# A change to a kernel

A Trainium2 kernel in raw Bass. Each change is traced through the code before it is run; then its result is given, and at the end why.

## The inputs

From the reference program:

~~~python
D_MODEL = 1024
BATCH = 1
SEQ = 256
DEPTH = 2
N_HEADS = 16
HEAD_DIM = D_MODEL // N_HEADS
D_FF = ((8 * D_MODEL // 3 + 127) // 128) * 128
CONV_WIDTH = 3
CHUNK = 64
Q_BLOCK = 128
N_A_LAYERS = DEPTH // 2
N_B_LAYERS = DEPTH - N_A_LAYERS
RMS_EPS = 1e-6
FORGET_BIAS = 3.0
N_MIXERS = 2
N_ATTN_LAYERS = (DEPTH + 1) // 2
N_REC_LAYERS = DEPTH // 2
HEAD_DIM_2 = 64
N_HEADS_2 = D_MODEL // HEAD_DIM_2
N_KV_HEADS = 2
GROUP = N_HEADS_2 // N_KV_HEADS
ATTN_WIDTH = N_HEADS_2 * HEAD_DIM_2
KV_WIDTH = N_KV_HEADS * HEAD_DIM_2
ATTN_IN = 2 * ATTN_WIDTH + 2 * KV_WIDTH
WINDOW = 128
ATTN_BLOCK = 128
ROPE_THETA = 500000.0
ROPE_DIM = HEAD_DIM_2 // 4
REC_HEADS = 8
REC_KEY_DIM = 128
REC_VALUE_DIM = D_MODEL // REC_HEADS
FORGET_DIM = REC_HEADS * REC_KEY_DIM
REC_WIDTH = REC_HEADS * REC_VALUE_DIM
REC_IN = 2 * FORGET_DIM + 2 * REC_WIDTH
REC_CHUNK = 32
NORM_EPS = 1e-6
_drawn_inputs = setup_inputs
def setup_inputs(seed=0):
    out = dict(first_inputs(seed))
    for name, value in second_inputs(seed + 1).items():
        if name != "x":
            out[name + "_2"] = value
    return out
def setup_inputs(seed=0):
    import zlib
    import numpy as np
    out = dict(_drawn_inputs(seed))
    spreads = {}
    factors = {'pre_norm_w_2': 3.141,
     'post_norm_w_2': 4.831,
     'attn_sinks_2': 5.254,
     'rec_lb_logits_2': 2.802,
     'rec_gnorm_w_2': 27.207,
     'attn_b_out_2': 8.0}
    for name, (base, spread) in spreads.items():
        noise = np.random.default_rng([zlib.crc32(name.encode()), seed]).standard_normal(out[name].shape)
        drawn = base * np.exp(spread * noise) if base else spread * noise
        out[name] = __import__('jax').numpy.asarray(drawn.astype(out[name].dtype))
    for name, factor in factors.items():
        out[name] = (out[name] * factor).astype(out[name].dtype)
    return out
~~~

## The kernel

This version passes the check below. Parts that the changes do not touch are left out, as marked.

~~~python
from contextlib import ExitStack
import numpy as np
import concourse.bass as bass
from concourse import mybir
F32 = mybir.dt.float32
F32R = mybir.dt.float32r
BF16 = mybir.dt.bfloat16
I32 = mybir.dt.int32
I8 = mybir.dt.int8
ALU = mybir.AluOpType
ACT = mybir.ActivationFunctionType
AX = mybir.AxisListType
P = 128
D = 1024
T = 256
TT = T // P
KT = D // P
# ... lines 18 to 20 left out
FF = 2816
NJ = FF // 256
# ... lines 23 to 27 left out
ROPE_HALF = 8
# ... lines 29 to 61 left out
def build(nc, stream, pvec, post_g, x_in, wf, bf, b_in, b_out, sinks, gnorm, pos, out):
    with ExitStack() as ctx:
# ... lines 64 to 71 left out
        xT_hi, xT_lo = xT[:, :, 0, :], xT[:, :, 1, :]
        oT_hi = sb("oT_hi", [P, KT, T], F32R)
# ... lines 74 to 82 left out
        ident = sb("ident", [P, P])
# ... lines 84 to 100 left out
        ang = sb("ang", [P, 4, TT, ROPE_HALF])
        cosin = sb("cosin", [P, 2, TT, ROPE_HALF])
# ... lines 103 to 112 left out
        psC = ctx.enter_context(nc.psum_tensor("psC", [P, 4, 512], F32))
        psD = ctx.enter_context(nc.psum_tensor("psD", [P, 4, 512], F32))
# ... lines 115 to 120 left out
        half_lo = sem("half_lo")
        first_x = sem("first_x")
        first_rows = sem("first_rows")
        last_rows_new = sem("last_rows_new")
        hi_done = sem("hi_done")
        lo_done = sem("lo_done")
        unit_done = sem("unit_done")
# ... lines 128 to 156 left out
        kv_hi_done = sem("kv_hi_done")
        kv_lo_done = sem("kv_lo_done")
        rows_done = sem("rows_done")
        xT_turned = sem("xT_turned")
        xT_hi_done = sem("xT_hi_done")
        xT_lo_done = sem("xT_lo_done")
        h_new = sem("h_new")
# ... lines 164 to 167 left out
        rope = {n: sem(f"rope_{n}") for n in ("arg", "sin", "applied", "turned", "copied")}
        gate = {n: sem(f"gate_{n}") for n in ("z", "tanh", "made")}
        ffn = [{n: sem(f"ffn{i}_{n}") for n in ("upper", "lower", "added", "scaled", "centre", "tap1", "gate", "up", "gelu", "g", "g_hi", "g_lo")} for i in range(2)]
        rec = {n: sem(f"rec_{n}") for n in ("bound", "bounds", "sigmoid", "silu", "cleared", "ready", "decayed", "total", "level", "cross", "crossed",
# ... lines 172 to 226 left out
        def col(name, i=0, n=1):
            return pv[:, PV[name] + i:PV[name] + i + n]
# ... lines 229 to 236 left out
        def squares(n, tt, c):
            steps_ = post_steps(n // 2) if n % 2 else post_steps(1)
            return 2 * TT * n + steps_.index((tt, c)) + 1
# ... lines 240 to 247 left out
            return psD[:, 2 * tt + c, :]
        def xpart(n, b):
# ... lines 250 to 255 stand in the diff
            return ap.rearrange("p (b t) -> p b t", t=P)
        def diagonal(ap):
# ... lines 258 to 265 left out
        def _(sp):
            def quarter(q):
                cols = slice(512 * q, 512 * q + 512)
                sp.dma_start(raw[:, 0, cols], stream[0, :, cols]).then_inc(quarter_loaded[q], 16)
# ... lines 270 to 276 left out
            def load(u, slot):
                sp.wait_ge(lo_done, u - RAW + 1)
# ... lines 279 to 285 left out
            for tt in range(TT):
                for c in range(2):
# ... lines 288 to 290 left out
                    sp.wait_ge(h_new, 2 * TT * 5 + 2 * tt + c + 1)
                    cols = slice(768 if (tt, c) == (1, 1) else 512 * c, 512 * c + 512)
                    sp.dma_start(out[0, tt * P:tt * P + P, cols], h[:, tt, cols]).then_inc(stored, 16)
            sp.wait_ge(stored, 16 * (2 * TT + 1))
        @block.gpsimd
        def _(pool):
            nc.gpsimd.memset(ident[:, :], 0.0).then_inc(pool_step, 1)
# ... lines 298 to 346 left out
            for dst, src in ((wf_sb[:, :, 0:H], wf), (wf_sb[:, :, 32:F2], wf), (bf_sb[0:H, :], bf), (bf_sb[32:F2, :], bf),
                             (sink_bc[:, :], sinks.partition_broadcast(P)), (gn_bc[:, :], gnorm.partition_broadcast(P))):
                pool.dma_start(dst, src).then_inc(small_loaded, 16)
            pool.dma_start(gbc[:, :], post_g[0].partition_broadcast(P)).then_inc(gbc_loaded, 16)
            pool.dma_start(pv[:, PV["conv"]:NPV], pvec[:, PV["conv"]:NPV]).then_inc(conv_loaded, 16)
            def next_gain(i):
                pool.wait_ge(h_new, 2 * TT * i)
# ... lines 354 to 383 left out
        def _(act):
# ... lines 385 to 389 left out
            nsplit = [0]
            def split_hi(u, slot, raw_slot, loads, peeled):
# ... lines 392 to 394 left out
                nc.scalar.activation(w_hi[:, slot, :], raw[:, raw_slot, :], ACT.Copy).then_inc(hi_done, 1)
            def split_to(n):
                for u in range(nsplit[0], min(n, NU)):
                    split_hi(u, u % HL, u % RAW, whole_loads(u), True)
                nsplit[0] = max(nsplit[0], min(n, NU))
            def split_quarter(u, q):
                cols = slice(512 * q, 512 * q + 512)
# ... lines 402 to 409 left out
            def split_half(u, i):
                cols = slice(1024 * i, 1024 * i + 1024)
                if i == 0:
                    assert u == nsplit[0]
                    act.wait_ge(raw_loaded[u % RAW], 16 * whole_loads(u))
                    act.wait_ge(unit_done, u - HL + 1)
                nc.scalar.activation(w_hi[:, u % HL, cols], raw[:, u % RAW, cols], ACT.Copy).then_inc(hi_done if i else half_hi, 1)
                if i:
                    nsplit[0] = u + 1
            def early_quarter(u, q):
                cols = slice(512 * q, 512 * q + 512)
                if u < EARLY:
                    act.wait_ge(quarter_loaded[4 * u + q], 16)
                elif q == 0:
                    act.wait_ge(raw_loaded[u % RAW], 16 * whole_loads(u))
                nc.scalar.activation(w_hi[:, u, cols], raw[:, u, cols], ACT.Copy).then_inc(hi_done if q == 3 else quarter_hi, 1)
                nsplit[0] = u + 1
            def mean_square(n, tt, c, src, junk):
                nc.scalar.activation(junk, src, ACT.Square, scale=D ** -0.5,
# ... lines 429 to 431 left out
            def pre(n, gain):
# ... lines 433 to 442 stand in the diff
                    ins.then_inc(xT_hi_done, 1)
                    if n == 0:
                        early_quarter(0, b)
                    if n in SECOND and b in (1, 2):
                        split_half(SECOND[n], b - 1)
            def pre_square(n, tt, c):
                if n == 0:
                    act.wait_ge(x_loaded[tt], 16)
                else:
                    act.wait_ge(h_new, 2 * TT * (n - 1) + 2 * tt + c + 1)
                nc.scalar.activation(junk(tt, c), h[:, tt, 512 * c:512 * c + 512], ACT.Square, scale=D ** -0.5,
                                     accum_out=st[:, 2 * n, c, tt:tt + 1]).then_inc(norm_ss, 1)
            def pre_squares(n, tt):
# ... lines 456 to 464 stand in the diff
                    act.wait_ge(*rows_wait(i, tt, c))
# ... lines 466 to 468 left out
            def evac(name, c, dst, n):
                chunk_wait(name, c)
                act.wait_ge(row_scale, TT * n + 2)
                nc.scalar.activation(dst, bank(E0[name] + c, 1), ACT.Copy, scale=st[:, 2 * n, 4, 1:2]).then_inc(chunk_freed_s, 1)
            def conv_ffn(layer):
# ... lines 474 to 481 stand in the diff
                        act.wait_ge(f["scaled"], 2 * j + g + 1)
                        for a in range(2):
                            at = PV["conv"] + layer * 176 + (2 * j + a) * 8 + g * 4
                            ins = nc.scalar.activation(cv[:, par, g, a, :], xs[:, g, a, :], ACT.Identity,
                                                       scale=pv[:, bass.ds(at + 2, 1)], bias=pv[:, bass.ds(at + 3, 1)])
                        ins.then_inc(f["centre"], 1)
                def lower(j, up_done):
                    for g in range(2):
# ... lines 490 to 494 left out
                        nc.scalar.activation(x_low[:, g], psC[:, at:at + 2, T:2 * T], ACT.Copy).then_inc(f["lower"], 1)
# ... lines 496 to 499 left out
                def gate_hi(j, par, peeled):
# ... lines 501 to 503 left out
                    nc.scalar.activation(gT_hi[:, par].rearrange("p a t -> p (a t)"), gf, ACT.Copy).then_inc(f["g_hi"], 1)
                def chunk(j):
# ... lines 506 to 515 left out
                    if j < NJ - 1:
                        split_to(u0 + 3 * j + 5)
# ... lines 518 to 523 stand in the diff
                        def split(k):
                            first = u0 + 3 * (3 + par) + k
# ... lines 526 to 533 left out
                nsplit[0] = u0 + 3 * (NJ - 2) + 2
                for j in (NJ - 2, NJ - 1):
                    chunk(j)
            def stick():
# ... lines 538 to 552 left out
                def out_hi(p):
                    act.wait_ge(s["out"], p + 1)
                    nc.scalar.activation(oT_hi[:, p, :], psD[:, 2 * (p % 2), 0:T], ACT.Copy).then_inc(s["ohi"], 1)
                def values_evac(g):
# ... lines 557 to 559 left out
                    for tt in range(TT):
                        ins = nc.scalar.activation(vt[:, tt, 256 * g:256 * g + 256], bank(e, 0)[:, 256 * tt:256 * tt + 256], ACT.Copy,
                                                   scale=st[:, 0, 4, tt:tt + 1])
# ... lines 563 to 590 left out
            def probs_turned(w, p):
# ... lines 592 to 595 left out
                nc.scalar.activation(pair_pT[w][p % 2], psD[:, 2 * (p % 2):2 * (p % 2) + 2, 0:384], ACT.Copy).then_inc(s["pT"], 1)
            def fox():
                s = sm[0]
                u0 = U0["fox_kv"]
                def out_hi(p):
                    act.wait_ge(s["out"], p + 1)
                    nc.scalar.activation(oT_hi[:, p, :], psD[:, 2 * (p % 2), 0:T], ACT.Copy).then_inc(s["ohi"], 1)
                def values_evac(g):
# ... lines 604 to 606 left out
                    for tt in range(TT):
                        ins = nc.scalar.activation(vt[:, tt, 256 * g:256 * g + 256], bank(e, 0)[:, 256 * tt:256 * tt + 256], ACT.Copy,
                                                   scale=st[:, 4, 4, tt:tt + 1])
# ... lines 610 to 621 left out
            def window():
                s = sm[1]
                u0 = U0["at_z"]
                def gate_tanh(i):
# ... lines 626 to 628 left out
                    for a in range(2):
                        nc.scalar.activation(gate_th[:, a, :], zT[:, 2 * i + a, :], ACT.Tanh, bias=half_bz[:, 2 * i + a:2 * i + a + 1],
                                             scale=0.5)
# ... lines 632 to 635 left out
                def out_hi(p):
                    act.wait_ge(s["gated"], p + 1)
                    nc.scalar.activation(oT_hi[:, p, :], gated_t[:, p % 2, :], ACT.Copy).then_inc(s["ohi"], 1)
# ... lines 639 to 669 left out
            nc.scalar.activation(neg_tri_r[:, :], neg_tri[:, :], ACT.Copy).then_inc(consts_act, 1)
            act.wait_ge(ones_made, 1)
            nc.scalar.activation(neg_ones_r[:, :], neg_ones[:, :], ACT.Copy).then_inc(consts_act, 1)
# ... lines 673 to 694 left out
            nc.scalar.activation(wf_hi, wf_sb, ACT.Copy).then_inc(consts_act, 1)
            act.wait_ge(consts_pool, N_CONSTS)
            nc.scalar.activation(sel_r, sel, ACT.Copy).then_inc(forget["sel"], 1)
# ... lines 698 to 719 left out
            nc.scalar.activation(bout, bout_row, ACT.Copy, scale=-1.0).then_inc(bias_split, 1)
# ... lines 721 to 730 left out
            nc.scalar.activation(lbv[:, 2, :], lbv[:, 0, :], ACT.Sigmoid, scale=-1.0).then_inc(rec["bounds"], 1)
            def sigmoids(c):
# ... lines 733 to 735 left out
                nc.scalar.activation(kk[:, half], LV[:, half], ACT.Sigmoid, scale=-1.0).then_inc(rec["sigmoid"], 1)
# ... lines 737 to 759 left out
            nc.scalar.activation(sc_cross, cross_banks.rearrange("p b n -> p (b n)"), ACT.Copy).then_inc(rec["crossed"], 1)
# ... lines 761 to 765 left out
            def out_hi(b):
                for tt in range(TT):
                    act.wait_ge(rec["turned"], 2 * b + tt + 1)
                    nc.scalar.activation(oT_hi[:, 4 * b:4 * b + 4, tt * P:tt * P + P], blocks4(turned_bank(tt, b)),
                                         ACT.Copy).then_inc(rec["ohi"], 1)
# ... lines 771 to 784 left out
        def _(dve):
# ... lines 786 to 793 left out
            nsplit = [0]
            def split_lo(u, slot, raw_slot):
                dve.wait_ge(hi_done, u + 1)
                V.tensor_tensor(w_lo[:, slot, :], raw[:, raw_slot, :], w_hi[:, slot, :].bitcast(F32),
                                ALU.subtract).then_inc(lo_done, 1)
            def split_to(n):
                for u in range(nsplit[0], min(n, NU)):
                    split_lo(u, u % HL, u % RAW)
                nsplit[0] = max(nsplit[0], min(n, NU))
            def split_quarter(u, q):
                cols = slice(512 * q, 512 * q + 512)
                if q == 0:
                    assert u == nsplit[0]
                    dve.wait_ge(hi_done, u + 1)
                ins = V.tensor_tensor(w_lo[:, u % HL, cols], raw[:, u % RAW, cols], w_hi[:, u % HL, cols].bitcast(F32), ALU.subtract)
                if q == 3:
                    ins.then_inc(lo_done, 1)
# ... lines 811 to 820 stand in the diff
                if i:
                    nsplit[0] = u + 1
            def early_quarter(u, q):
                cols = slice(512 * q, 512 * q + 512)
# ... lines 825 to 828 left out
                V.tensor_tensor(w_lo[:, u, cols], raw[:, u, cols], w_hi[:, u, cols].bitcast(F32),
                                ALU.subtract).then_inc(lo_done if q == 3 else quarter_lo, 1)
                nsplit[0] = u + 1
            def half_mean(n, tt):
                at = slice(tt, tt + 1)
                dve.wait_ge(norm_ss, squares(n, tt, 0))
                V.tensor_scalar(st[:, n, 2, at], st[:, n, 0, at], EPS, None, ALU.add).then_inc(norm_half, 1)
            def row_mean(n, tt):
                at = slice(tt, tt + 1)
# ... lines 838 to 840 left out
            def pre(n, gain):
                for b in range(4):
                    if n in SECOND and b == 2:
                        pre_means(n)
# ... lines 845 to 851 stand in the diff
                        early_quarter(0, b)
                    if n in SECOND and b in (1, 2):
                        split_half(SECOND[n], b - 1)
            def pre_means(n):
                stats = st[:, 2 * n]
                dve.wait_ge(norm_ss, squares(2 * n, 1, 1))
                V.scalar_tensor_tensor(stats[:, 3, :], stats[:, 0, :], EPS, stats[:, 1, :], ALU.add, ALU.add).then_inc(pre_mean, 1)
            def pre_diagonals(n):
# ... lines 860 to 862 left out
                for tt in range(TT):
                    V.tensor_scalar(scale_diag[:, tt * P:tt * P + P], ident[:, :], st[:, 2 * n, 4, tt:tt + 1], None,
# ... lines 865 to 868 left out
            def post(i):
                n = 2 * i + 1
                dve.wait_ge(gbc_loaded, 16 * (i + 1))
                def gain(tt, c):
                    cols = slice(512 * c, 512 * c + 512)
                    dve.wait_ge(norm_ss, squares(n, tt, c))
                    V.tensor_tensor(hn[:, tt, cols], o_bank(i, tt, c), gbc[:, cols], ALU.mult).then_inc(norm_gain, 1)
                def update(tt, c):
                    cols = slice(512 * c, 512 * c + 512)
                    dve.wait_ge(norm_gain, 2 * TT * i + 2 * tt + c + 1)
                    dve.wait_ge(norm_scale, TT * i + tt + 1)
                    V.scalar_tensor_tensor(h[:, tt, cols], hn[:, tt, cols], st[:, n, 4, tt:tt + 1], h[:, tt, cols], ALU.mult,
                                           ALU.add).then_inc(h_new, 1)
# ... lines 882 to 884 left out
                gain(0, 1)
                update(0, 0)
                update(0, 1)
                if i != 4:
                    gain(1, 0)
                half_mean(n, 1)
                row_mean(n, 1)
                if i == 4:
                    gain(1, 0)
                gain(1, 1)
# ... lines 895 to 902 stand in the diff
                else:
                    update(1, 0)
                    dve.wait_ge(norm_gain, 2 * TT * i + 4)
                    for lo, hi, signal in ((512, 768, last_rows_new), (768, 1024, h_new)):
                        V.scalar_tensor_tensor(h[:, 1, lo:hi], hn[:, 1, lo:hi], st[:, n, 4, 1:2], h[:, 1, lo:hi], ALU.mult,
                                               ALU.add).then_inc(signal, 1)
# ... lines 909 to 916 left out
            def evac_features(name, c, dst, scale=None, signal=None, first=0):
                chunk_wait(name, c)
                for b in range(2):
                    k = 4 * (c - first) + 2 * b
                    src, out_ = along(bank(E0[name] + c, b)), dst[:, k:k + 2, :]
# ... lines 922 to 925 left out
                    if signal is not None and b == 0:
                        ins.then_inc(signal, 1)
                ins.then_inc(chunk_freed_v, 1)
                if signal is not None:
                    dve.wait_ge(chunk_freed_v, V_FREED[E0[name] + c])
                    V.memset(st[:, 0, 3, :], 0.0).then_inc(signal, 1)
# ... lines 932 to 1001 left out
            def stick():
# ... lines 1003 to 1020 left out
                    V.tensor_tensor(st_klo[p], part, st_khi[p].bitcast(F32), ALU.subtract).then_inc(s["split"], 1)
                def out_lo(p):
# ... lines 1023 to 1028 stand in the diff
                    split_to(u0 + 3 * g + 5)
                    keep(2 * g)
# ... lines 1031 to 1053 left out
            def normalize(w, p):
                s = sm[w]
                pair = slice(2 * p, 2 * p + 2)
# ... lines 1057 to 1062 left out
                    ins = V.tensor_tensor(part, part, bc(rsum[:, w, pair, q], b - a), ALU.mult)
                ins.then_inc(s["norm"], 1)
# ... lines 1065 to 1071 stand in the diff
                dve.wait_ge(unit_done, U0["fox_kv"] + 2 * g + 1)
                V.tensor_tensor(kT[:, 2 * g:2 * g + 2, :], along(bank(E0["fox_kv"] + 2 * g, 0)), row_bc, ALU.mult).then_inc(chunk_freed_v, 1)
            def fox():
                s = sm[0]
                u0 = U0["fox_kv"]
                def out_lo(p):
                    dve.wait_ge(s["ohi"], p + 1)
                    V.tensor_tensor(oT_lo[:, p, :], psD[:, 2 * (p % 2), 0:T], oT_hi[:, p, :].bitcast(F32), ALU.subtract).then_inc(s["olo"], 1)
# ... lines 1080 to 1101 left out
            def keys_and_values():
                e = E0["at_kv"]
                dve.wait_ge(unit_done, U0["at_kv"] + 1)
                for tt in range(TT):
                    kv, r = bank(e, tt), st[:, 8, 4, tt:tt + 1]
# ... lines 1107 to 1111 left out
                dve.wait_ge(rope["sin"], 1)
# ... lines 1113 to 1115 left out
                V.tensor_copy(kdup[:, :, :, 1, :], keys).then_inc(rope["applied"], 1)
# ... lines 1117 to 1122 left out
            def rotate_queries(c):
                dve.wait_ge(chunk_freed_v, V_FREED[E0["at_q"] + c])
                rope_rows(8 * c, 8, 4 + 16 * c).then_inc(rope["applied"], 1)
            def copy_turned(c):
                dve.wait_ge(rope["turned"], c + 1)
                for b in range(2):
                    src = psD[:, b, :] if c == 0 else psC[:, 2 * b + 1, :]
# ... lines 1130 to 1133 left out
                ins.then_inc(rope["copied"], 1)
            def window():
# ... lines 1136 to 1151 left out
                def out_lo(p):
                    dve.wait_ge(s["ohi"], p + 1)
                    V.tensor_tensor(oT_lo[:, p, :], gated_t[:, p % 2, :], oT_hi[:, p, :].bitcast(F32), ALU.subtract).then_inc(s["olo"], 1)
# ... lines 1155 to 1205 left out
            def rope_angles():
# ... lines 1207 to 1214 left out
                settle(V.tensor_scalar(ang[:, 1, :, :], ang[:, 1, :, :], MAGIC, None, ALU.subtract))
# ... lines 1216 to 1219 left out
                for piece in (c1, c2, c3):
                    settle(V.scalar_tensor_tensor(ang[:, 0, :, :], ang[:, 1, :, :], -piece, ang[:, 0, :, :], ALU.mult, ALU.add))
                settle(V.tensor_scalar(ang[:, 2, :, :], ang[:, 0, :, :], 3.1415925, -3.1415925, ALU.min, ALU.max))
                settle(magnitude(ang[:, 1, :, :], ang[:, 2, :, :]))
                V.tensor_scalar(ang[:, 3, :, :], ang[:, 1, :, :], -1.0, float(np.float32(np.pi / 2)), ALU.mult,
                                ALU.add).then_inc(rope["arg"], 1)
            V.memset(ones_row[:, :], 1.0)
# ... lines 1227 to 1237 stand in the diff
            split_to(U0["ffn0"] + 1)
            post(0)
# ... lines 1240 to 1315 left out
            V.tensor_tensor(lbv[:, 0, :], col("lb1", 0, 8), col("lb0", 0, 8), ALU.subtract).then_inc(rec["bound"], 1)
            def head(ap, k):
                return ap[:, T * k:T * k + T]
            def gates(c):
# ... lines 1320 to 1324 left out
                ins.then_inc(rec["ready"], 1)
            q_all = qT[:, :, :].rearrange("p k t -> p (k t)")
            QA = X[0]
            def first_queries(c):
                half = slice(1024 * c, 1024 * c + 1024)
                dve.wait_ge(rec["silu"], c + 1)
                dve.wait_ge(rec["ready"], c + 1)
                V.tensor_tensor(QA[:, half], q_all[:, half], keep_f[:, half], ALU.mult).then_inc(rec["decayed"], 1)
            def decay(n):
# ... lines 1334 to 1337 left out
                q4, k4 = level_view(QA, m), level_view(kk, m)
                V.tensor_tensor(q4[:, :, 1, :], q4[:, :, 1, :], total[:, :, 0:1].to_broadcast([P, nb, m]), ALU.mult)
                V.tensor_tensor(k4[:, :, 0, :], k4[:, :, 0, :], total[:, :, 1:2].to_broadcast([P, nb, m]),
                                ALU.mult).then_inc(rec["decayed"], 1)
            def block_totals():
                for n in range(1, 7):
                    total = totals[n - 1].rearrange("p (b two) -> p b two", two=2)
                    V.tensor_tensor(totals[n], total[:, :, 0], total[:, :, 1], ALU.mult).then_inc(rec["total"], 1)
                    dve.wait_ge(rec["total"], n)
            tiles = sc_diag.rearrange("p (g t) -> p g t", t=P)
            def pick_diagonal():
                dve.wait_ge(consts_pool, N_CONSTS)
                dve.wait_ge(rec["level"], 1)
                dve.wait_ge(rec["cleared"], 1)
                for half in range(2):
                    ins = V.copy_predicated(tiles[:, 8 * half:8 * half + 8, :], mask_level[:, 0, :].unsqueeze(1).to_broadcast([P, 8, P]),
                                            psD_rows[:, half, :].rearrange("p (g t) -> p g t", t=P))
                ins.then_inc(rec["picked"], 1)
# ... lines 1356 to 1371 left out
            split_to(rq + 3)
# ... lines 1373 to 1386 stand in the diff
            decay(2)
# ... lines 1388 to 1403 left out
            def gain_gate(c):
                dve.wait_ge(rec["silu"], c + 3)
                part = hn[:, :, 512 * c:512 * c + 512].rearrange("p t (h v) -> p t h v", v=P)
                gain = gn_bc[:, :].unsqueeze(1).unsqueeze(1).to_broadcast([P, TT, 4, P])
                V.tensor_tensor(part, part, gain, ALU.mult).then_inc(rec["gate"], 1)
# ... lines 1409 to 1429 left out
            def out_lo(b):
                for tt in range(TT):
                    dve.wait_ge(rec["ohi"], 2 * b + tt + 1)
                    V.tensor_tensor(oT_lo[:, 4 * b:4 * b + 4, tt * P:tt * P + P], blocks4(turned_bank(tt, b)),
                                    oT_hi[:, 4 * b:4 * b + 4, tt * P:tt * P + P].bitcast(F32), ALU.subtract).then_inc(rec["olo"], 1)
# ... lines 1435 to 1452 left out
        def _(pe):
# ... lines 1454 to 1461 left out
            def transposes(n, tt, ks):
                for k in ks:
                    if n == 0 and k == 0:
# ... lines 1465 to 1474 stand in the diff
                    stay_warm(psD[:, 3, 0:P], 7, ident)
                    for tt in range(TT):
                        transposes(0, tt, range(KT))
                    stay_warm(psD[:, 3, 0:P], 2, ident)
                    return
                transposes(n, 0, range(KT))
                stay_warm(xpart(n, 3)[:, T + P:2 * T], 10, neg_tri_r)
# ... lines 1482 to 1487 left out
            def x_hi_wait(n, b):
                pe.wait_ge(xT_hi_done, xt_base(n) + b + 1)
# ... lines 1490 to 1494 left out
            def x_lo_wait(n, b):
                pe.wait_ge(xT_lo_done, xt_base(n) + b + 1)
# ... lines 1497 to 1500 left out
            def features_half(u, uslot, e, half, xt):
                hi = w_hi[:, uslot, :].rearrange("p (k n) -> p k n", k=4)
                lo = w_lo[:, uslot, :].rearrange("p (k n) -> p k n", k=4)
                pe.wait_ge(lo_done, u + 1)
# ... lines 1505 to 1512 left out
            def up_wide(u, uslot, half, e, half_done, banks_free):
                hi = w_hi[:, uslot, :].rearrange("p (k n) -> p k n", k=4)
                lo = w_lo[:, uslot, :].rearrange("p (k n) -> p k n", k=4)
                pe.wait_ge(lo_done, u + 1)
                for a in range(4):
                    if half == 0 and a % 2 == 0 and banks_free[a // 2] is not None:
                        pe.wait_ge(*banks_free[a // 2])
                    for k in range(4):
# ... lines 1521 to 1523 left out
                        ins = MM(psC[:, up_bank(e, a), 0:T], lo[:, k, a * P:a * P + P], xT[:, kk_, 0, :], start=False,
                                 stop=(kk_ == KT - 1), skip_group_check=True)
# ... lines 1526 to 1528 left out
            def features_first(u0, e, xt, n):
                for half in range(2):
# ... lines 1531 to 1537 stand in the diff
                        return psC[:, 2 * (e % 2) + a // 2, (a % 2) * T:(a % 2) * T + T]
                    for b in range(2 * half, 2 * half + 2):
                        if b == 3:
                            spread_scales(n)
                            pe.wait_ge(lo_done, u + 1)
                        for kk_ in (2 * b, 2 * b + 1):
                            x_k_wait(n, kk_)
                            k = kk_ % 4
                            for a in range(4):
# ... lines 1547 to 1560 stand in the diff
                    e = E0[name] + c
                    wait_banks(e)
                    if pre_n is not None and c == 0:
                        features_first(U0[name], e, xt, pre_n)
                        continue
                    if pre_n == 2 and c == 1:
                        pe.wait_ge(kv_lo_done, 2)
                    for half in range(2):
                        u = U0[name] + 2 * c + half
                        features_half(u, u % HL, e, half, xt)
            def token_rows(u, out, half, tt, xt):
                hi = unit_hi(u).rearrange("p (k n) -> p k n", k=4)
                lo = unit_lo(u).rearrange("p (k n) -> p k n", k=4)
                for k in range(4):
                    kk_ = 4 * half + k
                    ins = product3(out, (xt[0][:, kk_, tt * P:tt * P + P], xt[1][:, kk_, tt * P:tt * P + P]),
                                   (hi[:, k, :], lo[:, k, :]), start=(kk_ == 0), stop=(kk_ == KT - 1))
                return ins
            def tokens_half(u, outs, half, xt):
                pe.wait_ge(lo_done, u + 1)
# ... lines 1581 to 1583 left out
            def narrow_first(u, e, xt, n):
                hi, lo = (a(u).rearrange("p (k n) -> p k n", k=KT) for a in (unit_hi, unit_lo))
                pe.wait_ge(lo_done, u + 1)
                for tt in range(TT):
                    out, rows = bank(e, tt)[:, 0:256], slice(tt * P, tt * P + P)
                    for b in range(4):
                        for k in (2 * b, 2 * b + 1):
                            if tt == 0:
                                x_k_wait(n, k)
# ... lines 1593 to 1603 stand in the diff
                    e = E0[name] + c
                    wait_banks(e)
                    for half in range(2):
                        tokens_half(U0[name] + 2 * c + half, [bank(e, tt) for tt in range(TT)], half, xt)
            def quartered(u, e, xt):
                hi, lo = (a(u).rearrange("p (k n) -> p k n", k=KT) for a in (unit_hi, unit_lo))
                outs_ = [bank(e, 0)[:, a * T:a * T + T] for a in range(2)]
                def weights_lo(b):
                    if b < 3:
                        pe.wait_ge(quarter_lo, 3 * u + b + 1)
                    else:
                        pe.wait_ge(lo_done, u + 1)
                def weights_hi(b):
                    if b < 3:
                        pe.wait_ge(quarter_hi, 3 * u + b + 1)
# ... lines 1619 to 1625 stand in the diff
                        if u == 0:
                            x_k_wait(0, k)
# ... lines 1628 to 1639 left out
            def conv_ffn(layer):
# ... lines 1641 to 1643 left out
                def down_part(d, u, uslot, par, tt, c, first=False, last=False):
                    hi = w_hi[:, uslot, :].rearrange("p (k n) -> p k n", k=2)
                    lo = w_lo[:, uslot, :].rearrange("p (k n) -> p k n", k=2)
                    pe.wait_ge(lo_done, u + 1)
# ... lines 1648 to 1686 left out
                def last_two(i, tt, c):
                    d = NJ - 2 + i
                    return down_part(d, u + 5 + i, (u + 5 + i) % HL, d % 2, tt, c, last=(i == 1))
# ... lines 1690 to 1698 stand in the diff
                a, half = part // 2, part % 2
                if part == 0:
                    wait_banks(e)
                    pe.wait_ge(lo_done, u + 1)
                hi, lo = (w(u).rearrange("p (k n) -> p k n", k=KT) for w in (unit_hi, unit_lo))
                out = bank(e, 0)[:, a * T:a * T + T]
                for k in range(4 * half, 4 * half + 4):
                    ins = product3(out, (hi[:, k, a * P:a * P + P], lo[:, k, a * P:a * P + P]), (xT_hi[:, k, :], xT_lo[:, k, :]),
                                   start=(k == 0 and a == 0), stop=(k == KT - 1))
                if part == 3:
                    ins.then_inc(unit_done, 1)
            def tokens_piece(e, u, part):
# ... lines 1711 to 1716 stand in the diff
                rows = slice(tt * P, tt * P + P)
                for k in range(4 * half, 4 * half + 4):
                    ins = product3(out, (xT_hi[:, k, rows], xT_lo[:, k, rows]), (hi[:, k, :], lo[:, k, :]),
                                   start=(k == 0 and tt == 0), stop=(k == KT - 1))
                if part == 3:
                    ins.then_inc(unit_done, 1)
            def out_piece(i, u0, c, tt, tiles, first):
                u = u0 + (2 if tiles[0] >= 4 else 0) + c
                pe.wait_ge(lo_done, u + 1)
                hi, lo = (w(u).rearrange("p (k n) -> p k n", k=4) for w in (unit_hi, unit_lo))
                rows = slice(tt * P, tt * P + P)
# ... lines 1728 to 1739 left out
            def turn_probs(w, p):
                s = sm[w]
                pe.wait_ge(s["norm"], p + 1)
                for r in range(2):
                    for b in range(3):
                        cols = slice(P * b, P * b + P)
# ... lines 1746 to 1852 left out
            def fox():
# ... lines 1854 to 1875 left out
                def forget_product():
                    pe.wait_ge(consts_dve, 2)
                    out = psD[0:F2, 2, 0:T]
                    for b in range(4):
# ... lines 1880 to 1883 left out
                        pe.wait_ge(kv_lo_done, b + 1)
# ... lines 1885 to 1887 left out
                pe.wait_ge(kv_lo_done, 4)
# ... lines 1889 to 1943 left out
            def window():
# ... lines 1945 to 1954 left out
                def logits(p):
                    if p >= 2:
                        pe.wait_ge(s["gated"], p - 1)
                    if p == 4:
                        pe.wait_ge(rope["copied"], 2)
# ... lines 1960 to 1963 left out
                def turn_queries():
                    pe.wait_ge(rope["applied"], 3)
# ... lines 1966 to 1969 left out
                    ins.then_inc(rope["turned"], 1)
                def out_ready(p):
                    pe.wait_ge(s["olo"], p)
                pe.wait_ge(rope["copied"], 1)
# ... lines 1974 to 2056 left out
            pe.wait_ge(rope["applied"], 2)
# ... lines 2058 to 2065 left out
            ins.then_inc(rope["turned"], 1)
# ... lines 2067 to 2072 left out
            def level_diagonal():
                pe.wait_ge(rec["ready"], 2)
# ... lines 2075 to 2123 left out
            for name, c in (("rec_i", 0), ("rec_i", 1), ("rec_z", 0), ("rec_z", 1)):
                e = E0[name] + c
                wait_banks(e)
                for half in range(2):
                    u = U0[name] + 2 * c + half
                    pe.wait_ge(lo_done, u + 1)
# ... lines 2130 to 2155 left out
SECOND = {1: U0["ffn0"] + 1, 2: U0["fox_q"] + 1, 3: U0["ffn1"] + 1, 5: U0["rec_f"] + 1}
HALVED = list(SECOND.values())
def whole_loads(u):
    return u // RAW + (u % RAW >= EARLY)
def xt_base(n):
    return 4 * n
# ... lines 2162 to 2167 left out
def ffn_units(up, down):
    cols = np.stack([up[:, :FF].reshape(D, NJ, 256), up[:, FF:].reshape(D, NJ, 256)], axis=2)
# ... lines 2170 to 2214 left out
~~~

## The check

Each version is built for the chip and then run in the instruction-level simulator with its race detector on. The run must end, and the outputs must be finite and agree with the reference within bounds. A version can fail by a data race, a semaphore race, a deadlock, NaN or inf, wrong values, a read of memory that it has not written, or a refusal by the build. The simulator fills memory that was never written with NaN and refuses most reads of bytes that still belong to an earlier tile. The race detector takes semaphore waits and drains, with what follows from them, as order. Queue order serves between TensorE's matmuls and transposes, except in the row-tile case below; on another engine it does not order a compute instruction's write after an earlier compute instruction's read, whatever the distance. It also counts as data races, when nothing orders them, two engines on one PSUM bank and 32-partition quadrant, reads included; two matmuls from different row tiles of one tiling mode into one bank and quadrant; and two Pool instructions in which different Q7 cores both read or both write the same 16 partitions, the cores being counted from each operand's start partition. A wait on an engine's compute instruction covers its earlier compute instructions. Most reads of SBUF or PSUM bytes last written under another tensor's name are refused, padding included.

## Change 1, to the kernel above

~~~diff
--- before.py
+++ after.py
@@ -250,6 +250,9 @@
             if n % 2:
                 return psD[:, b, :]
             return psC[:, 2 * ((E_FIRST[n] + 1) % 2) + b, :] if b < 2 else psD[:, b - 2, :]
+        def xtile(n, k):
+            b, at = (k // 2, (k % 2) * T) if n == 0 else (k % 4, (k // 4) * T)
+            return xpart(n, b)[:, at:at + T]
         def spread_bank(n):
             return psD[:, 0 if n % 2 else 3, 0:T]
         def blocks(ap):
@@ -433,10 +436,9 @@
                 for b in range(4):
                     if n in SECOND and b in (1, 2):
                         pre_square(n, 1, b - 1)
-                    act.wait_ge(xT_turned, KT * TT * n + KT + 2 * b + 2)
-                    src = xpart(n, b)
                     for k in (2 * b, 2 * b + 1):
-                        ins = nc.scalar.activation((oT_hi if n == 2 else xT_hi)[:, k, :], src[:, (k % 2) * T:(k % 2) * T + T], ACT.Copy,
+                        act.wait_ge(xT_turned, KT * TT * n + KT + (k + 1 if n else 2 * b + 2))
+                        ins = nc.scalar.activation((oT_hi if n == 2 else xT_hi)[:, k, :], xtile(n, k), ACT.Copy,
                                                    scale=col(gain, k))
                         if k == 0:
                             ins.then_inc(first_x, 1)
@@ -456,9 +458,11 @@
                 for c in range(2):
                     pre_square(n, tt, c)
             def keys_x(b):
-                act.wait_ge(xT_lo_done, xt_base(2) + b + 1)
+                act.wait_ge(xT_lo_done, xt_base(2) + 4)
+                if b > 1:
+                    act.wait_ge(kv_lo_done, b - 1)
                 for k in (2 * b, 2 * b + 1):
-                    ins = nc.scalar.activation(xT_hi[:, k, :], xpart(2, b)[:, (k % 2) * T:(k % 2) * T + T], ACT.Copy, scale=col("kv", k))
+                    ins = nc.scalar.activation(xT_hi[:, k, :], xtile(2, k), ACT.Copy, scale=col("kv", k))
                 ins.then_inc(kv_hi_done, 1)
             def post(i):
                 for tt, c in post_steps(i):
@@ -474,8 +478,6 @@
                 f, u0, e0 = ffn[layer], U0[f"ffn{layer}"], E0[f"ffn{layer}"]
                 if layer == 0:
                     act.wait_ge(conv_loaded, 16)
-                    act.wait_ge(rope["arg"], 1)
-                    nc.scalar.activation(cosin[:, :, :, :], ang[:, 2:4, :, :], ACT.Sin).then_inc(rope["sin"], 1)
                 act.preload_act_table_set("gelu_apprx_tanh_and_others")
                 def centre(j, par):
                     for g in range(2):
@@ -518,6 +520,10 @@
                     gate_hi(j, j % 2, True)
                 for j in range(3):
                     chunk(j)
+                    if layer == 0 and j == 1:
+                        act.wait_ge(rope["arg"], 1)
+                        nc.scalar.activation(cosin[:, :, :, :], ang[:, 2:4, :, :], ACT.Sin).then_inc(rope["sin"], 1)
+                        act.preload_act_table_set("gelu_apprx_tanh_and_others")
                 with act.Fori(0, (NJ - 5) // 2) as i:
                     for par in range(2):
                         j = 2 * i + (3 + par)
@@ -811,10 +817,9 @@
                     nsplit[0] = u + 1
             def split_half(u, i):
                 cols = slice(1024 * i, 1024 * i + 1024)
-                if i:
+                if i or u not in HALVED:
                     dve.wait_ge(hi_done, u + 1)
                 else:
-                    assert u == nsplit[0]
                     dve.wait_ge(half_hi, HALVED.index(u) + 1)
                 V.tensor_tensor(w_lo[:, u % HL, cols], raw[:, u % RAW, cols], w_hi[:, u % HL, cols].bitcast(F32),
                                 ALU.subtract).then_inc(lo_done if i else half_lo, 1)
@@ -845,7 +850,7 @@
                     dve.wait_ge(xT_hi_done, xt_base(n) + b + 1)
                     for k in (2 * b, 2 * b + 1):
                         hi, lo = (oT_hi, oT_lo) if n == 2 else (xT_hi, xT_lo)
-                        ins = V.scalar_tensor_tensor(lo[:, k, :], xpart(n, b)[:, (k % 2) * T:(k % 2) * T + T], col(gain, k),
+                        ins = V.scalar_tensor_tensor(lo[:, k, :], xtile(n, k), col(gain, k),
                                                      hi[:, k, :].bitcast(F32), ALU.mult, ALU.subtract)
                     ins.then_inc(xT_lo_done, 1)
                     if n == 0:
@@ -895,8 +900,7 @@
                 if i < 5:
                     dve.wait_ge(norm_gain, 2 * TT * i + 3)
                     dve.wait_ge(norm_scale, TT * i + 2)
-                    for q, signal in ((0, first_rows), (1, h_new)):
-                        cols = slice(256 * q, 256 * q + 256)
+                    for cols, signal in ((slice(0, P), first_rows), (slice(P, 512), h_new)):
                         V.scalar_tensor_tensor(h[:, 1, cols], hn[:, 1, cols], st[:, n, 4, 1:2], h[:, 1, cols], ALU.mult,
                                                ALU.add).then_inc(signal, 1)
                     update(1, 1)
@@ -1023,6 +1027,8 @@
                     dve.wait_ge(s["ohi"], p + 1)
                     V.tensor_tensor(oT_lo[:, p, :], psD[:, 2 * (p % 2), 0:T], oT_hi[:, p, :].bitcast(F32), ALU.subtract).then_inc(s["olo"], 1)
                 queries(0)
+                for i in range(2):
+                    split_half(u0 + 2, i)
                 split_to(u0 + 4)
                 for g in range(4):
                     keys(g)
@@ -1065,7 +1071,7 @@
             def keys_x(b):
                 dve.wait_ge(kv_hi_done, b + 1)
                 for k in (2 * b, 2 * b + 1):
-                    ins = V.scalar_tensor_tensor(xT_lo[:, k, :], xpart(2, b)[:, (k % 2) * T:(k % 2) * T + T], col("kv", k),
+                    ins = V.scalar_tensor_tensor(xT_lo[:, k, :], xtile(2, k), col("kv", k),
                                                  xT_hi[:, k, :].bitcast(F32), ALU.mult, ALU.subtract)
                 ins.then_inc(kv_lo_done, 1)
             def fox_keys(g):
@@ -1227,11 +1233,10 @@
             V.memset(eps_t[:, :], EPS).then_inc(consts_dve, 1)
             dve.wait_ge(pv_loaded, 16)
             pre(0, "sb_pre")
+            pre_means(0)
             for q in range(4):
                 early_quarter(1, q)
-            pre_means(0)
             pre_diagonals(0)
-            split_to(3)
             pre_spread(0)
             stick()
             dve.wait_ge(small_loaded, 16 * 6)
@@ -1373,14 +1378,14 @@
             gates(1)
             split_to(rq + 4)
             evac_features("rec_q", 0, qT)
+            block_totals()
             split_to(ri + 1)
             first_queries(0)
             evac_features("rec_q", 1, qT)
             split_to(ri + 2)
             first_queries(1)
+            pick_diagonal()
             split_to(ri + 3)
-            pick_diagonal()
-            block_totals()
             decay(1)
             pick(1)
             split_to(ri + 4)
@@ -1465,10 +1470,9 @@
                         pe.wait_ge(x_loaded[tt], 16)
                     if n and tt and k == 0:
                         pe.wait_ge(first_rows, n)
-                    elif n and k % 4 == 2 * tt * (k < 4):
+                    elif n and k in ((0, 4), (1, 4))[tt]:
                         pe.wait_ge(h_new, 2 * (TT * (n - 1) + tt) + k // 4 + 1)
-                    at = (k % 2) * T + tt * P
-                    nc.tensor.transpose(xpart(n, k // 2)[:, at:at + P], h[:, tt, k * P:k * P + P], ident[:, :]).then_inc(xT_turned, 1)
+                    nc.tensor.transpose(xtile(n, k)[:, tt * P:tt * P + P], h[:, tt, k * P:k * P + P], ident[:, :]).then_inc(xT_turned, 1)
             def turn(n):
                 if n == 0:
                     pe.wait_ge(ident_made, 1)
@@ -1531,7 +1535,7 @@
                     u = u0 + half
                     hi, lo = (a(u).rearrange("p (k n) -> p k n", k=4) for a in (unit_hi, unit_lo))
                     if half:
-                        pe.wait_ge(half_lo, HALVED.index(u) + 1)
+                        pe.wait_ge(half_lo, HALVED.index(u) + 2)
                     else:
                         pe.wait_ge(lo_done, u + 1)
                     def out(a):
@@ -1547,14 +1551,14 @@
                                 MM(out(a), hi[:, k, a * P:a * P + P], xt[0][:, kk_, :], start=(kk_ == 0 and a % 2 == 0), stop=False,
                                    skip_group_check=True)
                                 MM(out(a), lo[:, k, a * P:a * P + P], xt[0][:, kk_, :], start=False, stop=False, skip_group_check=True)
-                        if b == 0:
-                            transposes(n, 1, range(4, KT))
                         x_lo_wait(n, b)
                         for kk_ in (2 * b, 2 * b + 1):
                             k = kk_ % 4
                             for a in range(4):
                                 ins = MM(out(a), hi[:, k, a * P:a * P + P], xt[1][:, kk_, :], start=False, stop=(kk_ == KT - 1),
                                          skip_group_check=True)
+                        if b < 2:
+                            transposes(n, 1, (2 * b + 4, 2 * b + 5))
                     ins.then_inc(unit_done, 1)
             def features(name, n, xt, pre_n=None):
                 for c in range(n):
@@ -1593,11 +1597,11 @@
                             MM(out, xt[0][:, k, rows], hi[:, k, :], start=(k == 0), stop=False, skip_group_check=True)
                             MM(out, xt[0][:, k, rows], lo[:, k, :], start=False, stop=False, skip_group_check=True)
                         if tt == 0:
-                            if b == 0:
-                                transposes(n, 1, range(4, KT))
                             x_lo_wait(n, b)
                         for k in (2 * b, 2 * b + 1):
                             ins = MM(out, xt[1][:, k, rows], hi[:, k, :], start=False, stop=(k == KT - 1), skip_group_check=True)
+                        if tt == 0 and b < 2:
+                            transposes(n, 1, (2 * b + 4, 2 * b + 5))
                 ins.then_inc(unit_done, 1)
             def tokens(name, n, xt):
                 for c in range(n):
@@ -1619,7 +1623,7 @@
                     else:
                         pe.wait_ge(hi_done, u + 1)
                 for b in range(4):
-                    if u and b == 3:
+                    if u and b == 2:
                         spread_scales(0)
                     weights_hi(b)
                     for k in (2 * b, 2 * b + 1):
@@ -1690,9 +1694,9 @@
                 for c in range(2):
                     last_two(0, 0, c)
                 last_two(0, 1, 0)
-                last_two(0, 1, 1).then_inc(unit_done, 1)
                 for c in range(2):
                     last_two(1, 0, c).then_inc(rows_done, 1)
+                last_two(0, 1, 1).then_inc(unit_done, 1)
                 last_two(1, 1, 0).then_inc(rows_done, 1)
                 last_two(1, 1, 1).then_inc(unit_done, 1)
             def features_piece(e, u, part):
@@ -1711,6 +1715,11 @@
                 tt, half = part // 2, part % 2
                 if part == 0:
                     wait_banks(e)
+                    if u == 2:
+                        pe.wait_ge(half_lo, 1)
+                    else:
+                        pe.wait_ge(lo_done, u + 1)
+                if u == 2 and part == 1:
                     pe.wait_ge(lo_done, u + 1)
                 hi, lo = (w(u).rearrange("p (k n) -> p k n", k=KT) for w in (unit_hi, unit_lo))
                 out = bank(e, 0)[:, 256 * tt:256 * tt + 256]
~~~

### Trace

1. Hunks in order.
- `xtile(n, k)` is new. For n=0 it keeps the old layout. Otherwise tile k goes to part k%4, offset (k//4)*T.
- ACT `pre` waits on `xT_turned` per tile and reads `xtile`.
- ACT `keys_x` waits for all of `xT_lo_done`, plus `kv_lo_done` for b>1.
- The Sin into `cosin` moves behind chunk 1 of ffn0.
- DVE `split_half` now also takes units outside `HALVED`.
- DVE `pre` reads `xtile`.
- `post` splits h at column 128 instead of 256.
- `stick` halves unit u0+2, which adds a `half_lo` increment.
- DVE `keys_x` reads `xtile`.
- The start-up order changes: `pre_means(0)` is earlier and `split_to(3)` is gone.
- In the recurrent part, `block_totals` and `pick_diagonal` are earlier.
- Transposes get new waits and addresses.
- The `half_lo` wait becomes index+2.
- Second-half transposes are split into pairs after b=0 and b=1, in `features_first` and in `narrow_first`.
- `spread_scales(0)` moves to b=2.
- `last_two` is reordered.
- `tokens_piece` waits on `half_lo` for u=2.

2. `half_lo` counts. Unit 2 gives increment 1 (`split_half(u0 + 2, 0)`, waiting `hi_done` 3). `HALVED` entries 0 to 3 then give 2, 3, 4, 5. The PE waits `HALVED.index(u) + 2`, so the values match. `tokens_piece(u=2)` part 0 reads k=0..3, columns 0..1023, which is half 0. Part 1 reads columns 1024..2047 after `lo_done` 3. At i=1 `nsplit[0] = u + 1` gives 3, so `split_to(u0 + 4)` continues at unit 3. The counts agree, taking stick's u0 as 0.

3. Start-up order on DVE. `pre_means(0)` waits for the ACT squares of n=0. Could ACT need a DVE result that now comes later? The printed ACT splits wait on loads and `unit_done`, and unit 0 is finished without unit 1. `spread_scales(0)` at b=2 of unit 1 needs the diagonals, which follow the four `early_quarter(1, q)`, and none of those needs unit 1's product. It writes `psD` bank 3, while the x tiles of n=0 in psD occupy banks 0 and 1. No cycle is visible.

4. h columns. `first_rows` covers 0:128, which is tile k=0. `h_new` follows for 128:512. The PE waits `first_rows` at k=0 of tt=1 and `h_new` at k=1 with value 2*(TT*(n-1)+1)+1. Tile 4 waits one more. Every transpose reads columns already signalled.

5. Bank use for n odd, for example n=1: parts are `psD` banks 0..3. ACT b=0 reads tiles 0 and 1 in banks 0 and 1, each after its own turn. b=1 reads tiles 2 and 3 in banks 2 and 3 while DVE b=0 reads banks 0 and 1. The PE puts tiles 4 and 5 into banks 0 and 1 only behind `x_lo_wait(n, 0)`, and tiles 6 and 7 into banks 2 and 3 behind `x_lo_wait(n, 1)`. ACT at k=4 waits for `xT_turned` base+5, so DVE has left bank 0 by then. For b=3, ACT is in banks 2 and 3 and DVE b=2 in 0 and 1. The PSUM rule of the Trainium skill, that two engines must not share a bank and quadrant, is kept here.

6. `spread_bank` for n odd is `psD[:, 0, 0:T]`, and bank 0 now also holds tile 4. `spread_scales(n)` comes at b==3, after the b=2 pass made the PE wait `x_lo_wait(n, 2)`. That covers the ACT and DVE reads of tiles 4 and 5. The `stay_warm` target, part 3 at T+P:2T, is tile 7's tt=1 area, written later. Both are safe.

7. `keys_x` between ACT and DVE, n=2. ACT b=0 starts after `xT_lo_done` base+4. ACT b=1 reads parts 2 and 3 while DVE b=0 reads 0 and 1. ACT b=2 returns to parts 0 and 1 after `kv_lo_done` 1. ACT b=3 takes parts 2 and 3 after `kv_lo_done` 2. These two engines stay apart.

8. Who next writes those parts? For n=2, `xpart` gives `psC[:, 2 * ((E_FIRST[n] + 1) % 2) + b, :]` for parts 0 and 1: the psC pair opposite to the first chunk's. `features("fox_q", ..., pre_n=2)` puts chunk c=0 in pair E_FIRST%2 through `features_first`. Chunk c=1 has e one higher, so it writes exactly the pair holding parts 0 and 1. Its guard is unchanged:
`if pre_n == 2 and c == 1: pe.wait_ge(kv_lo_done, 2)`.
Under the old layout, parts 0 and 1 were tiles 0..3, last read by DVE `keys_x(0)` and `keys_x(1)`, so count 2 was exact. Now parts 0 and 1 hold tiles 0, 4, 1, 5. Tiles 4 and 5 are read by ACT and DVE `keys_x(2)`, whose completion is `kv_lo_done` 3.

9. Does anything else order that? At count 2, ACT `keys_x(2)` may be reading tile 4 from part 0 and DVE has yet to read it. `features_half` waits `lo_done` u+1 for u = U0["fox_q"]+2. That would help only if DVE splits that unit after `keys_x(2)`, and those DVE lines are left out. `wait_banks(e)` is also left out; its visible counterparts concern freed chunks, not key tiles. The existing explicit wait on `kv_lo_done` suggests that neither covered the key reads. `forget_product` waits `kv_lo_done` up to 4, but its place relative to chunk 1 is not printed. On the printed lines, the PE writes psC parts 0 and 1 against ACT and DVE reads in the same banks with no ordering. The bytes overlap as well, since the features cover both halves of each bank, so tiles 4 and 5 can be lost.

10. n=4, `narrow_first`: all four `x_lo_wait` calls run in tt=0, and the second-half transposes stand after b=0 and b=1. There is no later key reader, so this site is sound.

11. Sin move: ACT waits `rope["arg"]` later than before and reloads the gelu set afterwards; `rope["sin"]` still gets one increment. `last_two(1, 0, c)` needs `lo_done` for the last unit; its slot depends on a much earlier `unit_done`, not on the increment just delayed, if HL is above 1. `block_totals` moves ahead on DVE and waits only for its own semaphore. `pick_diagonal` before `split_to(ri + 3)` waits on `rec["level"]`. The PE's place for that product is partly left out, so a cycle cannot be shown.

12. Weighing: the half-unit counts, h split and bank rotation hold. The one guard that did not follow the layout is `kv_lo_done, 2` ahead of fox_q chunk 1, where the last reader of the reused psC banks is now `keys_x(2)`. The forecast is a data race in those psC banks between the PE's writes and the reads by ACT and DVE. The remaining doubt is that an unprinted wait or the split order covers it.

Verdict before the run: it fails with a data race (chance of passing: 27 in 100).

### Result

The version failed with a data race.

~~~text
PsumBankConflict: PSUM bank conflict (core 0): PE WRITE(psC) and the earlier DVE READ(psC) both use PSUM bank 0, partitions 0-31, and nothing orders them: the earlier instruction is DVE instruction #338 and engine PE is only synchronized with DVE instructions through #337.
Prior Instruction I-2411 : DVE TensorScalarPtr wait:S[kv_hi_done]>=3 out=[dt.float32r@xT_set+2304:[[4096, 128], [1, 256]]] in=[dt.float32@psC_set+256:[[2048, 128], [1, 256]], dt.float32@pv_set+12:[[432, 128], [1, 1]], dt.float32@xT_set+2048:[[4096, 128], [1, 256]]] op0=AluOpType.mult reverse0=False op1=AluOpType.subtract reverse1=False apply_transpose=False is_tensor_scalar_addr=False is_scalar_tensor_tensor=True is_tensor_tensor_scan=False negate_second_output=False 
Current Instruction I-5531 :  PE Matmult wait:S[lo_done]>=52 out=[dt.float32@psC_set:[[2048, 128], [1, 256]]] in=[dt.float32r@oT_hi_set:[[2048, 128], [1, 256]], dt.float32r@w_hi_set:[[6144, 128], [1, 128]]] start_tensor_calc=True stop_tensor_calc=False tile_size=(128, 128) tile_position=(0, 0) 
~~~

## Trying a fix

Steps 8 and 9 found it. DVE #338 reads psC_set+256 and writes xT_set+2304, so it is `keys_x(2)` on tile 4; `kv_lo_done` 2 does not cover it, and the PE is only synchronized through #337. The PE write at `lo_done` 52 reuses bank 0. Count 3 covers tiles 4 and 5.

~~~diff
--- before.py
+++ after.py
@@ -1569,5 +1569,5 @@
                         continue
                     if pre_n == 2 and c == 1:
-                        pe.wait_ge(kv_lo_done, 2)
+                        pe.wait_ge(kv_lo_done, 3)
                     for half in range(2):
                         u = U0[name] + 2 * c + half
~~~

Count 3 follows the DVE reads of tiles 4 and 5, and `kv_hi_done` 3 puts the ACT reads before those. A longer wait could close a cycle, but the message calls the DVE read earlier than this PE write, so that read did not need the write. Tiles left in psD were already last read by `keys_x(3)`. The remaining risk is a second fault in the reordered recurrent part, whose PE lines are mostly left out; a pass is likely. Chance of passing: 82 in 100.

The patched version failed with a data race.

~~~text
RaceCondition: Single-core race (core 0)
READ(arena) without proper synchronization with prior op WRITE(arena) which is DVE instruction #860, but this READ is only synchronized with DVE instructions through #854.
Prior Instruction I-3416 : DVE TensorScalarPtr out=[dt.float32@arena_set+1536:[[11264, 128], [1, 256]]] in=[dt.float32@arena_set+1536:[[11264, 128], [1, 256]], dt.float32@lbv_set+22:[[40, 128], [1, 1]], dt.float32@lbv_set+14:[[40, 128], [1, 1]]] op0=AluOpType.mult reverse0=False op1=AluOpType.add reverse1=False apply_transpose=False is_tensor_scalar_addr=False is_scalar_tensor_tensor=False is_tensor_tensor_scan=False negate_second_output=False 
Current Instruction I-3425 : DVE TensorTensor out=[dt.float32@kT_set:[[2048, 128], [1, 1024]]] in=[dt.float32@arena_set:[[11264, 128], [2, 1024]], dt.float32@arena_set+1:[[11264, 128], [2, 1024]]] op=AluOpType.mult  update:S[rec_total]++1
~~~

### A second try, on top of the first

The first fault is gone: the `psC` conflict no longer shows, and one that it hid does. DVE #860 writes arena+1536, 256 columns, with lbv+22 and lbv+14, the row-2 and row-1 entries of head 6; this is likely the keep gate in `gates(1)`. The reader, I-3425, multiplies even by odd elements of the first 2048 arena columns and raises `rec_total`: it is `block_totals` at n=1. DVE is synchronized only through #854. The change put `block_totals` ahead of both `first_queries` calls, whose `rec["ready"]` waits, up to count 2, had covered `gates(1)`. Its own waits count only its own products. It must wait for `rec["ready"]` 2 itself; inside the function, the early place is kept.

~~~diff
--- before.py
+++ after.py
@@ -1346,4 +1346,5 @@
                                 ALU.mult).then_inc(rec["decayed"], 1)
             def block_totals():
+                dve.wait_ge(rec["ready"], 2)
                 for n in range(1, 7):
                     total = totals[n - 1].rearrange("p (b two) -> p b two", two=2)
~~~

`gates(1)` stands earlier in the same DVE queue and its last instruction raises `rec["ready"]` to 2, so the wait covers the gate writes and adds no cycle. The products write kT, whose window readers should lie behind the rec_q evacuation. What remains is `pick_diagonal`, now ahead of `split_to(ri + 3)`: if the PE makes that level only after unit ri + 2, a deadlock follows. The PE order is left out, yet a pass is likely. Chance of passing: 80 in 100.

The patched version passed the check.

The pass confirms both waits together: `kv_lo_done` 3 closed the `psC` race, and `rec["ready"]` 2 the arena read that it had hidden. Each cures its fault and keeps the reordering. The pass also rules out the feared `pick_diagonal` deadlock. "The products write kT" is shown for `totals[1]` alone; the rest is a guess at left-out lines. The patched version was not run on a chip.

## Why change 1 failed

Two rules of the check decide the case. Two engines may not use one PSUM bank and quadrant unordered, reads included. On VectorE, queue order does not stand in for a wait between a write and a later read.

Before the change, psC parts 0 and 1 held tiles 0 to 3, so `kv_lo_done` 2 was exact; and `first_queries(1)` had waited for `rec["ready"]` 2 ahead of `block_totals`.

A chip is exposed to the first fault: the Trainium skill's PSUM page reports an error and wrong data when such accesses coincide, and later features could overwrite tile 4's columns before they are read. For the second, its VectorE page measures stale same-engine reads, gone after one intervening VectorE instruction. Here `evac_features("rec_q", 0, qT)` intervenes, so a stale value is less likely there, but the order is still not given by a wait.

The trace in hindsight. Steps 8 and 9 decided the first fault: "completion is `kv_lo_done` 3", against the unchanged 2. The first run settles step 9's doubt: neither `lo_done` 52, nor `wait_banks`, nor `forget_product` ordered the read. Those lines, `n=4` in step 10 and HL in step 11 rested on left-out code or a guess.

Step 11 tested `block_totals` for a cycle alone and missed the wait that it had inherited. Step 12's "The one guard that did not follow the layout" is true of the layout, but its weighing leaves out a second guard, `rec["ready"]` 2, which was lost by the move. The run of the first try showed it.

Step 5's "only behind `x_lo_wait(n, 0)`" is false for the first 128 rows, and so is its like for tiles 6 and 7: `turn` runs `transposes(n, 0, range(KT))`, which puts the tt=0 halves of tiles 4 to 7 into the banks earlier. The step's conclusion stands, because ACT's first wait on `xT_turned` already counts all of those transposes.

To carry over. When a change permutes which tile lives in which PSUM bank, recompute for every later access to that bank from another engine the count its wait needs, from the last earlier use under the new layout. When a block moves ahead of others on its engine, list the waits it used to inherit from them, and restore those that its reads and writes still need.
